# Two-layer trunk: gated delta rule, causal attention and squared-ReLU MLPs

A Trainium2 kernel in Tile, and a series of changes to it. Each change is traced through the code, then its result is given.

The kernel runs 256 tokens of width 1024 through a gated delta-rule layer, an MLP, an attention layer, a second MLP and a final norm, with the residual stream kept feature-major until the last down projection. `unit()` streams weights as 200 units of 4 KiB per partition: a DMA fills `wf`, ScalarE rounds it into `wh`, VectorE forms the remainder `wl`, and `prep` runs `LEAD` units ahead over 3, 5 and 5 slots. Each projection of streamed weights is a sum of three products of high and low halves, accumulated in a PSUM bank whose written-bits one `start` clears. `ORDER` and `ATT` fix the order in which head projections, decays, triangular inverses, softmaxes and value products are written. Tile derives all semaphores from the tile accesses, and slot counts per tag bound how far the stages overlap.

## The inputs

The reference program's inputs, by name, type and shape:

~~~text
x: float32 [1, 256, 1024]
mix_norm_g: float32 [2, 1024]
mlp_norm_g: float32 [2, 1024]
dn_w_in: float32 [1, 1024, 4112]
dn_conv_w: float32 [1, 4, 3072]
dn_a_log: float32 [1, 8]
dn_dt_bias: float32 [1, 8]
dn_out_norm_g: float32 [1, 128]
dn_w_out: float32 [1, 1024, 1024]
mb_w_in: float32 [1, 1024, 3072]
mb_w_out: float32 [1, 1024, 1024]
mlp_w_up: float32 [2, 1024, 4096]
mlp_w_down: float32 [2, 4096, 1024]
final_norm_g: float32 [1024]
~~~

## The kernel

This version passes the check below.

~~~python
from contextlib import ExitStack
import concourse.bass as bass
import concourse.tile as tile
from concourse import mybir
from concourse._compat import with_exitstack
F32 = mybir.dt.float32
F32R = mybir.dt.float32r
I32 = mybir.dt.int32
AF = mybir.ActivationFunctionType
ALU = mybir.AluOpType
PSUM = bass.MemoryType.PSUM
P = 128
T = 256
D = 1024
KT = D // P
H = 8
FF = 4 * D
NFF = FF // P
EPS = 1e-6
QSCALE = P ** -0.5
CW = 1024
NUNIT = 200
LEAD = 4
WHALF = 8
WARM = 6
NLAST = 2
NTANH = 3
RS = 3.0 / 8
LASTCUT = 256
DCUT = 512
BANKS = {"acc": 3, "kt": 1, "kk": 1, "pc": 2, "pr": 1}
ROLE = {
    "acc": "acc", "norm": "pc", "gate": "acc", "gate2": "kk", "kqt": "pr", "vt": "kt", "kk0": "pc", "kk1": "kt",
    "ogt": "kk", "inv0": "pc", "inv1": "pc", "drow0": "pc", "drow1": "pr", "rec0": "kk", "rec1": "pc", "s0":
    "kk", "s1": "pc", "ptp": "pc", "pv0": "kt", "pv1": "acc", "outa": "pr", "outb": "pc", "outc": "acc", "outd":
    "pc"
}
START = "pa 0s 1s 2s 3s ba f f w w f f ca"
ORDER = (
    "G L k0 N k5 M K0 k3 D0 k2 K2 k1 D6 D2 K3 k4 D1 K1 s0 u2 u0 D3 k6 C K4 D4 D7 u3 u1 K6 i0 k7 K5 K7 v1 "
    "s1 u4 u6 D5 u5 u7 z0 i1 v0 r0 v3 o0 v2 r1 z1 o1"
)
ATT = (
    "q0 q1 s0 q2 q3 q4 s1 t0 q6 s3 t1 q5 s6 q7 t3 s5 s4 t6 V0 s2 p0 s7 t5 V1 t7 t4 p1 t2 p2 p3 p4 p5 p6 "
    "p7"
)
DN_ORDER = [(t[0], int(t[1:])) for t in ORDER.split() if t[0] in "kvz"]
AT_ORDER = [(t[0], int(t[1:])) for t in ATT.split() if t[0] in "qV"]
MAGIC = float(0x5F3759DF)
B0 = 8
ATANH = (1.0, 0.33333158, 0.20012427, 0.13980709, 0.14087329)
HG = 4
Q = 32
C_ID, C_TRI, C_NEG, C_SUP, C_BD, C_LOW = 0, 128, 256, 384, 416, 448
C_E = C_LOW + 96
C_DIST = C_E + B0
C_N = C_DIST + 384
G_MIX0, G_MIX1, G_MLP0, G_MLP1 = 0, 8, 16, 24
G_CONV, G_OUT, G_ALOG, G_DT = 32, 128, 129, 137
G_N = 145
@with_exitstack
def trunk_kernel(ctx: ExitStack, tc: tile.TileContext, xT, wst, wba, par, con, selc, gfin, out):
    nc = tc.nc
    const = ctx.enter_context(tc.tile_pool(name="const", bufs=1))
    wpool = ctx.enter_context(tc.tile_pool(name="wpool", bufs=5))
    act = ctx.enter_context(tc.tile_pool(name="act", bufs=2))
    act.tile([P, 48], F32, tag="fill", name="fill_act", bufs=1)
    small = ctx.enter_context(tc.tile_pool(name="small", bufs=4))
    psum = ctx.enter_context(tc.tile_pool(name="psum", bufs=1, space=PSUM))
    def bank(role, shape, name):
        tag = ROLE[role]
        return psum.tile(shape, F32, tag=tag, name=name, bufs=BANKS[tag])
    sz = act.tile([P, 2, D], F32, tag="h", name="sz")
    h0 = act.tile([P, KT, T], F32, tag="h", name="h0")
    pm = const.tile([P, G_N], F32, name="pm")
    wb = sz[:, 0, :(KT + 1) * 16].rearrange("p (k c) -> p k c", c=16)
    cn = const.tile([P, C_N], F32, name="cn")
    ident = cn[:, C_ID:C_ID + P]
    tri = cn[:, C_TRI:C_TRI + P]
    ones1 = const.tile([P, 1], F32, name="ones1")
    nc.vector.memset(ones1, 1.0)
    nc.vector.memset(wb[:, KT:], 0.0)
    ring = {}
    def prep(u):
        if u >= NUNIT or u in ring:
            return
        wf = wpool.tile([P, CW], F32, tag="wf", name=f"wf{u}", bufs=3)
        wh = wpool.tile([P, CW], F32R, tag="wh", name=f"wh{u}")
        wl = wpool.tile([P, CW], F32R, tag="wl", name=f"wl{u}")
        n = 2 if u < WHALF else 1
        for i in range(n):
            s = slice(i * CW // n, (i + 1) * CW // n)
            nc.sync.dma_start(wf[:, s], wst[u, :, s])
            nc.scalar.copy(wh[:, s], wf[:, s])
            nc.vector.tensor_sub(wl[:, s], wf[:, s], wh[:, s].bitcast(F32))
        ring[u] = (wh, wl)
    cur = [0]
    def unit():
        u = cur[0]
        cur[0] += 1
        for i in range(u, u + LEAD + 1):
            prep(i)
        return ring[u]
    def mm3(o, wh, wl, xh, xl, start, stop):
        nc.tensor.matmul(o, wh, xh, start=start, stop=False, skip_group_check=True)
        nc.tensor.matmul(o, wh, xl, start=False, stop=False, skip_group_check=True)
        nc.tensor.matmul(o, wl, xh, start=False, stop=stop, skip_group_check=True)
    def mm(o, l, r, start=True, stop=True):
        nc.tensor.matmul(o, l, r, start=start, stop=stop, skip_group_check=True)
    def rsqrt(x, n, name):
        y = small.tile([P, n], I32, tag=f"nw_i{n}", name=f"{name}_i", bufs=2)
        nc.vector.tensor_scalar(y, x.bitcast(I32), -0.5, MAGIC, op0=ALU.mult, op1=ALU.add)
        y = y.bitcast(F32)
        u = small.tile([P, n], F32, tag=f"nw_u{n}", name=f"{name}_u", bufs=2)
        w = small.tile([P, n], F32, tag=f"nw_w{n}", name=f"{name}_w", bufs=2)
        y2 = small.tile([P, n], F32, tag=f"nw_y{n}", name=f"{name}_y")
        nc.vector.tensor_mul(u, y, y)
        nc.vector.tensor_mul(u, u, x)
        nc.vector.scalar_tensor_tensor(w, u, -10.0 / 3, u, op0=ALU.add, op1=ALU.mult)
        nc.vector.scalar_tensor_tensor(y2, w, 5.0, y, op0=ALU.add, op1=ALU.mult)
        nc.vector.tensor_mul(u, y2, y2)
        nc.vector.scalar_tensor_tensor(u, u, -0.5 * RS * RS, x, op0=ALU.mult, op1=ALU.mult)
        nc.vector.scalar_tensor_tensor(y2, u, 1.5, y2, op0=ALU.add, op1=ALU.mult)
        return y2
    class Norm:
        def __init__(self, name, g0):
            self.name, self.g0 = name, g0
            t = {"n0": "a", "n1": "a", "n2": "b", "n3": "b"}[name]
            self.xh = act.tile([P, KT, T], F32R, tag="xh" + t, name=f"{name}_h", bufs=1)
            self.xl = act.tile([P, KT, T], F32R, tag="xl" + t, name=f"{name}_l", bufs=1)
            self.acc = small.tile([P, 2, T], F32, tag="nacc", name=f"{name}_acc", bufs=1)
        def feed(self, h, q):
            for kt in (2 * q, 2 * q + 1):
                g = pm[:, self.g0 + kt:self.g0 + kt + 1]
                nc.scalar.activation(self.xh[:, kt, :], h[:, kt, :], AF.Copy, scale=g)
                nc.vector.scalar_tensor_tensor(self.xl[:, kt, :], h[:, kt, :], g, self.xh[:, kt, :].bitcast(F32),
                                               op0=ALU.mult, op1=ALU.subtract)
            h2 = h[:, 2 * q:2 * q + 2, :]
            if q == 0:
                nc.scalar.activation(self.acc, h2, AF.Square)
            else:
                sq = small.tile([P, 2, T], F32, tag="nsq", name=f"{self.name}_sq{q}", bufs=2)
                nc.scalar.activation(sq, h2, AF.Square)
                nc.vector.tensor_add(self.acc, self.acc, sq)
        def finish(self):
            ps = bank("norm", [P, 512], f"{self.name}_ps")
            for tt in range(2):
                for k in range(2):
                    mm(ps[:, tt:tt + 1], self.acc[:, k, tt * P:(tt + 1) * P], ones1, tt + k == 0, k == 1)
            ms = small.tile([P, 2], F32, tag="nms", name=f"{self.name}_ms")
            nc.vector.tensor_scalar(ms, ps[:, :2], 1.0 / D, EPS, op0=ALU.mult, op1=ALU.add)
            r = rsqrt(ms, 2, self.name)
            self.col = small.tile([P, 2], F32, tag="ncol", name=f"{self.name}_col", bufs=2)
            nc.vector.tensor_scalar(self.col, r, RS, None, op0=ALU.mult)
            pb = bank("norm", [P, 512], f"{self.name}_pb")
            for tt in range(2):
                mm(pb[:, tt * P:(tt + 1) * P], self.col[:, tt:tt + 1].to_broadcast([P, P]), ident)
            self.bc = small.tile([P, T], F32, tag="nbc", name=f"{self.name}_bc", bufs=2)
            nc.scalar.copy(self.bc, pb[:, :T])
    def pair(nm, name):
        ps = bank("acc", [P, 2, T], f"ps_{name}")
        for c in range(2):
            wh, wl = unit()
            for k in range(4):
                kt = 4 * c + k
                for n in range(2):
                    s = slice((k * 2 + n) * P, (k * 2 + n + 1) * P)
                    mm3(ps[:, n, :], wh[:, s], wl[:, s], nm.xh[:, kt, :], nm.xl[:, kt, :],
                        kt == 0 and n == 0, kt == KT - 1)
        return ps
    def natural(nm, name):
        pss = [bank("acc", [P, 512], f"ps_{name}_{tt}") for tt in range(2)]
        for c in range(4):
            wh, wl = unit()
            for k in range(2):
                kt = 2 * c + k
                s = slice(k * 512, (k + 1) * 512)
                for tt in range(2):
                    t = slice(tt * P, (tt + 1) * P)
                    xh, xl = nm.xh[:, kt, t], nm.xl[:, kt, t]
                    o = pss[tt]
                    mm(o, xh, wh[:, s], kt == 0, False)
                    mm(o, xh, wl[:, s], False, False)
                    mm(o, xl, wh[:, s], False, kt == KT - 1)
        return pss
    def project_out(name, oh, ol, hin, nxt):
        pss = [bank("out" + "abcd"[i], [P, 2, T], f"ps_{name}_{i}") for i in range(4)]
        def piece(hd, n, w):
            s = slice(n * P, (n + 1) * P)
            mm3(pss[n // 2][:, n % 2, :], w[0][:, s], w[1][:, s], oh[:, hd, :], ol[:, hd, :],
                hd == 0 and n % 2 == 0, hd == H - 1)
        first = H - NLAST
        for hd in range(first):
            w = unit()
            for n in range(KT):
                piece(hd, n, w)
        w = [unit() for _ in range(first, H)]
        hout = act.tile([P, KT, T], F32, tag="h", name=f"h_{name}")
        for n in range(KT):
            for k in range(H - first):
                piece(first + k, n, w[k])
            if n % 2:
                i = n // 2
                nc.vector.tensor_add(hout[:, 2 * i:2 * i + 2, :], hin[:, 2 * i:2 * i + 2, :], pss[i])
                nxt.feed(hout, i)
        return hout
    def mlp_up(hp, name, nm):
        hp.tile([P, 336], F32, tag="fill", name=f"fill_{name}")
        hh = hp.tile([P, NFF, T], F32R, name=f"hh_{name}")
        hl = hp.tile([P, NFF, T], F32R, name=f"hl_{name}")
        for i in range(NFF // 2):
            ps = pair(nm, f"up_{name}_{i}")
            if i == 0:
                nm.finish()
            r1 = hp.tile([P, 2, T], F32, tag="r1", name=f"r1_{name}_{i}", bufs=2)
            nc.vector.scalar_tensor_tensor(r1, ps, 0.0, nm.bc[:, None, :].to_broadcast([P, 2, T]),
                                           op0=ALU.max, op1=ALU.mult)
            sq = hp.tile([P, 2, T], F32, tag="sq", name=f"sq_{name}_{i}", bufs=2)
            nc.scalar.activation(sq, r1, AF.Square)
            s = slice(2 * i, 2 * i + 2)
            nc.scalar.copy(hh[:, s, :], sq)
            nc.vector.tensor_sub(hl[:, s, :], sq, hh[:, s, :].bitcast(F32))
        return hh, hl
    def mlp(name, nm, hin, nxt):
        with tc.tile_pool(name=f"hid_{name}", bufs=1) as hp:
            hh, hl = mlp_up(hp, name, nm)
            hout = act.tile([P, KT, T], F32, tag="h", name=f"h_{name}")
            for i in range(KT // 2):
                ps = bank("acc", [P, 2, T], f"ps_dn_{name}_{i}")
                for c in range(8):
                    wh, wl = unit()
                    for k in range(4):
                        kt = 4 * c + k
                        for n in range(2):
                            s = slice((k * 2 + n) * P, (k * 2 + n + 1) * P)
                            mm3(ps[:, n, :], wh[:, s], wl[:, s], hh[:, kt, :], hl[:, kt, :],
                                kt == 0 and n == 0, kt == NFF - 1)
                nc.vector.tensor_add(hout[:, 2 * i:2 * i + 2, :], hin[:, 2 * i:2 * i + 2, :], ps)
                nxt.feed(hout, i)
        return hout
    def mlp_last(nm, hin):
        with tc.tile_pool(name="hid_last", bufs=1) as hp:
            hh, hl = mlp_up(hp, "m1", nm)
            gf = hp.tile([P, D], F32, name="gf")
            nc.sync.dma_start(gf, gfin)
            hg = hp.tile([P, 2, D], F32, name="hg")
            junk = hp.tile([P, 2, 512], F32, name="junk")
            ss = small.tile([P, 2, 3], F32, tag="ssf", name="ssf", bufs=1)
            def part(tt, a, b, k, o):
                f = slice(a, b)
                nc.vector.tensor_add(hin[:, tt, f], hin[:, tt, f], o)
                nc.scalar.activation(junk[:, tt, :b - a], hin[:, tt, f], AF.Square, accum_out=ss[:, tt, k:k + 1])
            def scaled(tt, a, b):
                nc.vector.scalar_tensor_tensor(hg[:, tt, a:b], hin[:, tt, a:b], RS, gf[:, a:b],
                                               op0=ALU.mult, op1=ALU.mult)
            def store(tt):
                so = small.tile([P, 1], F32, tag="sof", name=f"sof{tt}", bufs=2)
                if tt == 0:
                    nc.vector.tensor_scalar(so, ss[:, tt, 0:1], D * EPS, None, op0=ALU.add)
                else:
                    nc.vector.scalar_tensor_tensor(so, ss[:, tt, 0:1], D * EPS, ss[:, tt, 1:2],
                                                   op0=ALU.add, op1=ALU.add)
                ms = small.tile([P, 1], F32, tag="msf", name=f"msf{tt}", bufs=2)
                nc.vector.tensor_scalar(ms, ss[:, tt, 1 + tt:2 + tt], so, 1.0 / D, op0=ALU.add, op1=ALU.mult)
                r = rsqrt(ms, 1, f"fin{tt}")
                for a, b, q in ((0, DCUT, nc.sync), (DCUT, D, nc.scalar)):
                    if a == 0:
                        nc.vector.tensor_scalar(hg[:, tt, a:b], hg[:, tt, a:b], r, None, op0=ALU.mult)
                    else:
                        nc.scalar.activation(hg[:, tt, a:b], hg[:, tt, a:b], AF.Copy, scale=r)
                    q.dma_start(out[tt, :, a:b], hg[:, tt, a:b])
            for half in range(2):
                f0 = half * 512
                pss = [bank("acc", [P, 512], f"ps_last_{half}_{tt}") for tt in range(2)]
                pse = bank("pv0", [P, 512], f"ps_last_{half}_e")
                for c in range(0, NFF, 4):
                    w = [unit(), unit()]
                    for tt in range(2):
                        for a, b in ((0, LASTCUT), (LASTCUT, 512)) if half + tt == 2 else ((0, 512),):
                            o = pse[:, :b - a] if a else pss[tt][:, :b]
                            for k in range(4):
                                kt = c + k
                                wh, wl = w[k // 2]
                                s = slice(k % 2 * 512 + a, k % 2 * 512 + b)
                                xh, xl = hh[:, kt, tt * P:(tt + 1) * P], hl[:, kt, tt * P:(tt + 1) * P]
                                mm(o, xh, wh[:, s], kt == 0, False)
                                mm(o, xh, wl[:, s], False, False)
                                mm(o, xl, wh[:, s], False, kt == NFF - 1)
                            if c == NFF - 4:
                                part(tt, f0 + a, f0 + b, half + (a > 0), o)
                                scaled(tt, f0 + a, f0 + b)
                                if half == 1 and (tt == 0 or a):
                                    store(tt)
    wu = small.tile([P, 2, T], F32, tag="nsq", name="wu", bufs=2)
    nc.vector.memset(wu[:, 0], 1.0)
    tb = small.tile([P, 1], F32, tag="tb", name="tb", bufs=1)
    nc.scalar.activation(tb, ones1, AF.Square)
    pw = bank("gate", [P, 512], "warm")
    for _ in range(WARM):
        mm(pw[:, :T], wu[:, 0, :P], wu[:, 0])
    n0 = Norm("n0", G_MIX0)
    sel = act.tile([P, B0, P], F32, tag="xhb", name="sel", bufs=1)[:, :B0 - 1, :]
    queues = {"s": nc.sync, "a": nc.scalar}
    loads = {"p": (pm, par), "b": (wb[:, :KT], wba), "c": (cn[:, :C_SUP], con[:, :C_SUP])}
    for q in range(4):
        loads[str(q)] = (h0[:, 2 * q:2 * q + 2, :], xT[:, 2 * q:2 * q + 2, :])
    nprep = nfeed = 0
    for st in START.split():
        if st == "w":
            prep(nprep)
            nprep += 1
        elif st == "f":
            n0.feed(h0, nfeed)
            nfeed += 1
        else:
            queues[st[1]].dma_start(*loads[st[0]])
    with tc.tile_pool(name="gd", bufs=2) as gd:
        gates = {}
        NEG = cn[:, C_NEG:C_NEG + P]
        SUP = cn[:, C_SUP:C_SUP + Q]
        BD = cn[:, C_BD:C_BD + Q].rearrange("p (b j) -> p b j", j=B0)
        def project_gates():
            nc.vector.tensor_mul(wb[:, :KT], wb[:, :KT],
                                 pm[:, G_MIX0:G_MIX0 + KT].unsqueeze(2).to_broadcast([P, KT, 16]))
            pb = bank("gate", [P, 512], "ba_ps")
            wf = wb.rearrange("p k c -> p (k c)")
            for kt in range(KT):
                g = slice(kt % 4 * Q, kt % 4 * Q + Q)
                mm(pb[g, :T], wf[:, kt * 16:kt * 16 + Q], h0[:, kt, :], kt < 4, kt >= 4)
            baT = gd.tile([P, T], F32, name="baT", bufs=1)
            nc.scalar.copy(baT, pb[:, :T])
            return baT
        def make_gates(baT):
            pt = bank("gate2", [P, 2, P], "ba_pt")
            for tt in range(2):
                nc.tensor.transpose(pt[:, tt, :], baT[:, tt * P:(tt + 1) * P], ident)
            ba = gd.tile([P, 2, 16], F32, name="ba", bufs=1)
            nc.vector.reduce_sum(ba, pt.rearrange("p t (g c) -> p t c g", c=Q)[:, :, :16, :], axis=mybir.AxisListType.X)
            for tt in range(2):
                nc.vector.tensor_scalar(ba[:, tt, :], ba[:, tt, :], n0.col[:, tt:tt + 1], None, op0=ALU.mult)
            def t(name):
                return gd.tile([P, 2, H], F32, name=f"gt_{name}", bufs=1)
            beta = t("beta")
            nc.scalar.activation(beta, ba[:, :, :H], AF.Tanh, scale=0.5)
            nc.vector.tensor_scalar(beta, beta, 0.5, 0.5, op0=ALU.mult, op1=ALU.add)
            u = t("u")
            nc.vector.tensor_add(u, ba[:, :, H:], pm[:, None, G_DT:G_DT + H].to_broadcast([P, 2, H]))
            e = t("e")
            nc.vector.scalar_tensor_tensor(e, u, -1.0, u, op0=ALU.mult, op1=ALU.min)
            nc.scalar.activation(e, e, AF.Exp)
            z = t("z")
            nc.vector.tensor_scalar(z, e, 2.0, None, op0=ALU.add)
            nc.vector.reciprocal(z, z)
            nc.vector.tensor_mul(z, z, e)
            z2 = t("z2")
            nc.vector.tensor_mul(z2, z, z)
            p = t("p")
            nc.vector.tensor_scalar(p, z2, ATANH[4], None, op0=ALU.mult)
            for n in (3, 2, 1):
                nc.vector.scalar_tensor_tensor(p, p, ATANH[n], z2, op0=ALU.add, op1=ALU.mult)
            nc.vector.scalar_tensor_tensor(p, p, ATANH[0], z, op0=ALU.add, op1=ALU.mult)
            nc.vector.tensor_scalar(u, u, 0.0, None, op0=ALU.max)
            nc.vector.scalar_tensor_tensor(u, p, 2.0, u, op0=ALU.mult, op1=ALU.add)
            ea = gd.tile([P, H], F32, name="ea", bufs=1)
            nc.scalar.activation(ea, pm[:, G_ALOG:G_ALOG + H], AF.Exp)
            g = t("g")
            nc.vector.scalar_tensor_tensor(g, u, -1.0, ea[:, None, :].to_broadcast([P, 2, H]),
                                           op0=ALU.mult, op1=ALU.mult)
            pc = bank("gate2", [P, 512], "gc_ps")
            mm(pc[:, :2 * H], tri, g.rearrange("p t h -> p (t h)"))
            gc = t("gc")
            nc.vector.tensor_copy(gc.rearrange("p t h -> p (t h)"), pc[:, :2 * H])
            pl = bank("gate2", [P, 512], "gl_ps")
            mm(pl[:, :H], ident[:, 127:128].to_broadcast([P, P]), gc[:, 0, :])
            ngc = t("ngc")
            nc.vector.tensor_scalar(ngc, gc, -1.0, None, op0=ALU.mult)
            ngcx = gd.tile([P, H], F32, name="ngcx", bufs=1)
            nc.vector.tensor_sub(ngcx, pl[:, :H], gc[:, 0, :])
            gates.update(beta=beta, gc=gc, ngc=ngc, ngcx=ngcx)
        DD = {}
        def head_decay(hd):
            gc, ngc, ngcx = gates["gc"], gates["ngc"], gates["ngcx"]
            grp, j = divmod(hd, HG)
            if grp not in DD:
                DD[grp] = gd.tile([P, HG, 3, P], F32, tag="g6", name=f"dx{grp}", bufs=2)
            dx = DD[grp]
            ms = gd.tile([P, 2, P], F32, tag="ms", name=f"ms{hd}")
            prow = bank(f"drow{hd % 2}", [P, 3, P], f"row{hd}")
            for tt in range(2):
                nc.vector.tensor_scalar(ms[:, tt, :], NEG, gc[:, tt, hd:hd + 1], None, op0=ALU.add)
                nc.tensor.transpose(prow[:, tt, :], ms[:, tt, :], ident)
            nc.tensor.transpose(prow[:, 2, :], gc[:, 1, hd:hd + 1].to_broadcast([P, P]), ident)
            for tt in range(2):
                nc.scalar.activation(dx[:, j, tt, :], prow[:, tt, :], AF.Exp, bias=ngc[:, tt, hd:hd + 1])
            nc.scalar.activation(dx[:, j, 2, :], prow[:, 2, :], AF.Exp, bias=ngcx[:, hd:hd + 1])
        cins = [gd.tile([P, 2, T + 3], F32, name=f"cin{i}", bufs=1) for i in range(2)]
        for cin in cins:
            nc.gpsimd.memset(cin, 0.0)
        ncin = [0]
        def conv(ps, cols, name):
            cin = cins[ncin[0] % 2]
            ncin[0] += 1
            nc.vector.tensor_mul(cin[:, :, 3:], ps, n0.bc[:, None, :].to_broadcast([P, 2, T]))
            y = gd.tile([P, 2, T], F32, tag="y", name=f"y_{name}")
            for i in range(2):
                w = [pm[:, G_CONV + 4 * cols[i] + j:G_CONV + 4 * cols[i] + j + 1] for j in range(4)]
                nc.scalar.activation(y[:, i, :], cin[:, i, 0:T], AF.Copy, scale=w[0])
                for j in range(1, 4):
                    nc.vector.scalar_tensor_tensor(y[:, i, :], cin[:, i, j:j + T], w[j], y[:, i, :],
                                                   op0=ALU.mult, op1=ALU.add)
            return y
        KQ, SS, UA, RHO, RI, PP, XT, RV, OO, MM = ({} for _ in range(10))
        def group(grp):
            if grp in SS:
                return
            SS[grp] = small.tile([P, HG, 2, 2], F32, tag="ss", name=f"ss{grp}", bufs=2)
            pool, tag = (act, "xlb") if grp == 0 else (gd, "kq")
            KQ[grp] = pool.tile([P, HG, 2, 2, P], F32, tag=tag, name=f"kq{grp}", bufs=1)
            UA[grp] = gd.tile([P, HG, 3, 2, P], F32, tag="ua", name=f"ua{grp}")
        def do_kq(hd, ps):
            grp, j = divmod(hd, HG)
            group(grp)
            y = conv(ps, (8 + hd, hd), f"kq{hd}")
            a = KQ[grp][:, j]
            ya, ao = y.rearrange("p i (t c) -> p i t c", t=2), a.rearrange("p t i c -> p i t c")
            if hd < NTANH:
                t = gd.tile([P, 2, T], F32, tag="yy", name=f"th{hd}")
                nc.scalar.activation(t, y, AF.Tanh, scale=0.5)
                for i in range(2):
                    nc.vector.scalar_tensor_tensor(a[:, :, i, :], t[:, i, :].rearrange("p (t c) -> p t c", t=2), 1.0,
                                                   ya[:, i], op0=ALU.add, op1=ALU.mult)
            else:
                nc.scalar.activation(ao, ya, AF.Silu)
            pt = bank("kqt", [P, 4, P], f"kqt{hd}")
            sc = 0.5 if hd < NTANH else 1.0
            for i in range(4):
                nc.tensor.transpose(pt[:, i, :], a[:, i // 2, i % 2, :], ident)
            for i in range(4):
                nc.scalar.activation(pt[:, i, :], pt[:, i, :], AF.Square, scale=sc,
                                     accum_out=SS[grp][:, j, i // 2, i % 2:i % 2 + 1])
        def do_scales(grp):
            ss = SS[grp].rearrange("p h t i -> p (h t i)")
            nc.vector.tensor_scalar(ss, ss, EPS, None, op0=ALU.add)
            r = rsqrt(ss, 4 * HG, f"r{grp}").rearrange("p (h t i) -> p h t i", t=2, i=2)
            nt = min(max(NTANH - grp * HG, 0), HG)
            p = small.tile([P, HG, 2], F32, tag="p", name=f"p{grp}", bufs=2)
            v = small.tile([P, HG, 2], F32, tag="ri", name=f"ri{grp}", bufs=2)
            q = small.tile([P, HG, 2], F32, tag="rq", name=f"rq{grp}", bufs=2)
            beta = gates["beta"][:, :, grp * HG:(grp + 1) * HG].rearrange("p t h -> p h t")
            for h, f in ((slice(0, nt), 2.0), (slice(nt, HG), 1.0)):
                if h.start == h.stop:
                    continue
                rk = r[:, h, :, 0]
                nc.vector.scalar_tensor_tensor(p[:, h], rk, (RS / f) ** 2, rk, op0=ALU.mult, op1=ALU.mult)
                nc.vector.tensor_mul(p[:, h], p[:, h], beta[:, h])
                nc.vector.scalar_tensor_tensor(v[:, h], SS[grp][:, h, :, 0], RS * f, rk, op0=ALU.mult, op1=ALU.mult)
                nc.vector.tensor_scalar(q[:, h], r[:, h, :, 1], QSCALE * RS / f, None, op0=ALU.mult)
            PP[grp], RI[grp], RHO[grp] = p, v, q
        def do_ua(hd):
            grp, j = divmod(hd, HG)
            a, dx, p, ua = KQ[grp][:, j], DD[grp], PP[grp], UA[grp]
            p0 = bank("kk0", [P, 2, 2, P], f"kk0_{hd}")
            mm(p0.rearrange("p a b c -> p (a b c)"), a[:, 0, 0, :], a.rearrange("p a b c -> p (a b c)"))
            p1 = bank("kk1", [P, 2, P], f"kk1_{hd}")
            mm(p1.rearrange("p b c -> p (b c)"), a[:, 1, 0, :], a[:, 1].rearrange("p b c -> p (b c)"))
            for i, (src, tt) in enumerate(((p0[:, 0], 0), (p1, 1), (p0[:, 1], 0))):
                nc.vector.scalar_tensor_tensor(ua[:, j, i], src, p[:, j, tt:tt + 1],
                                               dx[:, j, i:i + 1, :].to_broadcast([P, 2, P]),
                                               op0=ALU.mult, op1=ALU.mult)
        def do_inv(grp):
            ua, n, role = UA[grp], 2 * HG, f"inv{grp}"
            quads = [slice(k, k + Q) for k in range(0, P, Q)]
            def at(u, r, c):
                return ua[r, u // 2, u % 2, 0, c]
            xt = gd.tile([P, n, P], F32, tag="xt", name=f"xt{grp}")
            xy = gd.tile([P, n, 2 * Q], F32, tag="yy", name=f"xy{grp}")
            x64, yc = xy[:2 * Q], xy[2 * Q:]
            nc.gpsimd.memset(xt, 0.0)
            nc.gpsimd.memset(x64, 0.0)
            uc = gd.tile([P, n, B0], F32, tag="uc", name=f"uc{grp}")
            t = gd.tile([P, HG, 2, Q], F32, tag="xd", name=f"t{grp}", bufs=1)
            for e in quads:
                nc.vector.tensor_mul(t[e], ua[e, :, 0:2, 0, e], SUP[e, None, None, :].to_broadcast([Q, HG, 2, Q]))
            t = t.rearrange("p h t j -> p (h t) j")
            nc.vector.tensor_add(uc, t[:, :, :B0], t[:, :, B0:2 * B0])
            for k in range(2 * B0, Q, B0):
                nc.vector.tensor_add(uc, uc, t[:, :, k:k + B0])
            xc = gd.tile([P, n, B0], F32, tag="xc", name=f"xc{grp}")
            nc.vector.tensor_copy(xc, cn[:, None, C_E:C_E + B0].to_broadcast([P, n, B0]))
            for j in range(B0 - 1, 0, -1):
                w = B0 - j
                pb = bank(role, [P, n, w], f"sb{grp}_{j}")
                mm(pb, sel[:, j - 1, :], xc[:, :, j:])
                m = gd.tile([P, n, B0], F32, tag="sm", name=f"sm{grp}_{j}")
                nc.vector.tensor_mul(m[:, :, :w], pb, uc[:, :, j:j + 1].to_broadcast([P, n, w]))
                nc.vector.tensor_sub(xc[:, :, j:], xc[:, :, j:], m[:, :, :w])
            xdt = gd.tile([P, n, Q], F32, tag="xdt", name=f"xdt{grp}", bufs=1)
            nc.vector.tensor_mul(xdt.rearrange("p n (b j) -> p n b j", j=B0),
                                 xc[:, :, None, :].to_broadcast([P, n, Q // B0, B0]),
                                 BD[:, None].to_broadcast([P, n, Q // B0, B0]))
            xd = gd.tile([P, n, Q], F32, tag="xd", name=f"xd{grp}", bufs=1)
            nc.vector.transpose(xd, xdt)
            b, k = B0, 0
            while b < Q:
                py = bank(role, [P, n, Q], f"py{grp}{b}")
                for u in range(n):
                    for e in quads:
                        mm(py[e, u, :], at(u, e, e), xd[e, u, :])
                y = gd.tile([P, n, Q], F32, tag="ya", name=f"y{grp}{b}", bufs=1)
                nc.vector.tensor_mul(y, py, cn[:, None, C_LOW + Q * k:C_LOW + Q * (k + 1)].to_broadcast([P, n, Q]))
                pd = bank(role, [P, n, Q], f"pd{grp}{b}")
                for u in range(n):
                    for e in quads:
                        mm(pd[e, u, :], y[e, u, :], xdt[e, u, :])
                nc.vector.tensor_sub(xdt, xdt, pd)
                nc.vector.transpose(xd, xdt)
                b, k = 2 * b, k + 1
            for e in quads:
                nc.vector.tensor_copy(xt[e, :, e], xdt[e])
            for e in quads[:2]:
                nc.vector.tensor_copy(x64[e, :, e], xd[e])
            py = bank(role, [P, n, Q], f"py{grp}{b}")
            y = gd.tile([P, n, Q], F32, tag="ya", name=f"y{grp}{b}", bufs=1)
            for i in (0, 2):
                e, f = quads[i], quads[i + 1]
                for u in range(n):
                    mm(py[f, u, :], at(u, e, f), xd[e, u, :])
            nc.scalar.copy(y[quads[1]], py[quads[1]])
            nc.scalar.copy(y[quads[3]], py[quads[3]])
            e, f = quads[:2]
            pd = bank(role, [P, n, Q], f"pd{grp}{b}")
            for i in (2, 0):
                e, f = quads[i], quads[i + 1]
                for u in range(n):
                    mm(pd[e, u, :], y[f, u, :], xdt[f, u, :])
            for i in (0, 2):
                e, f = quads[i], quads[i + 1]
                nc.vector.tensor_scalar(xt[e, :, f], pd[e], -1.0, None, op0=ALU.mult)
                if i == 0:
                    nc.vector.transpose(x64[f, :, e], xt[e, :, f])
            e, f = slice(0, 2 * Q), slice(2 * Q, P)
            ns = 2
            for q in range(ns):
                g = slice(q * n // ns, (q + 1) * n // ns)
                py = bank(role, [P, n // ns, 2 * Q], f"py{grp}{2 * b}{q}")
                for u in range(g.start, g.stop):
                    mm(py[f, u - g.start, :], at(u, e, f), x64[:, u, :])
                nc.vector.tensor_copy(yc[:, g], py[f])
            for q in range(ns):
                g = slice(q * n // ns, (q + 1) * n // ns)
                pd = bank(role, [P, n // ns, 2 * Q], f"pd{grp}{2 * b}{q}")
                for u in range(g.start, g.stop):
                    mm(pd[e, u - g.start, :], yc[:, u, :], xt[f, u, f])
                nc.vector.tensor_scalar(xt[e, g, f], pd[e], -1.0, None, op0=ALU.mult)
            XT[grp] = xt
        def do_v(k):
            grp, k = divmod(k, 2)
            if grp not in RV:
                RV[grp] = gd.tile([P, HG, 3, P], F32, tag="g6", name=f"rv{grp}", bufs=2)
            rv = RV[grp]
            hd = grp * HG + 2 * k
            ps = pair(n0, f"v{hd}")
            y = conv(ps, (16 + hd, 17 + hd), f"v{hd}")
            nc.scalar.activation(y, y, AF.Silu)
            pt = bank("vt", [P, 2, 2, P], f"vt{hd}")
            for j in range(2):
                for tt in range(2):
                    nc.tensor.transpose(pt[:, j, tt, :], y[:, j, tt * P:(tt + 1) * P], ident)
            for j in range(2):
                for tt in range(2):
                    nc.scalar.activation(rv[:, 2 * k + j, tt, :], pt[:, j, tt, :], AF.Copy,
                                         scale=RI[grp][:, 2 * k + j, tt:tt + 1])
        def do_rec(grp):
            ua, xt, rv = UA[grp], XT[grp], RV[grp]
            w = gd.tile([P, HG, 2, P], F32, tag="w", name=f"w{grp}", bufs=1)
            r1 = gd.tile([P, HG, P], F32, tag="og", name=f"rr1_{grp}")
            pw = bank(f"rec{grp}", [P, HG, P], f"pw0_{grp}")
            for j in range(HG):
                mm(pw[:, j, :], xt[:, 2 * j, :], rv[:, j, 0, :])
            nc.vector.tensor_copy(w[:, :, 0, :], pw)
            pc = bank(f"rec{grp}", [P, HG, P], f"pc_{grp}")
            for j in range(HG):
                mm(pc[:, j, :], ua[:, j, 2, 0, :], w[:, j, 0, :])
            nc.vector.tensor_sub(r1, rv[:, :, 1, :], pc)
            pw1 = bank(f"rec{grp}", [P, HG, P], f"pw1_{grp}")
            for j in range(HG):
                mm(pw1[:, j, :], xt[:, 2 * j + 1, :], r1[:, j, :])
            nc.vector.tensor_copy(w[:, :, 1, :], pw1)
            o = gd.tile([P, HG, 2, P], F32, tag="o", name=f"o{grp}")
            f2 = small.tile([P, HG, 2], F32, tag="gf", name=f"gf{grp}", bufs=2)
            for q in range(2):
                po = bank(f"rec{grp}", [P, 2, 2, P], f"po_{grp}{q}")
                for k in range(2):
                    j = 2 * q + k
                    mm(po[:, k, 0, :], ua[:, j, 0, 1, :], w[:, j, 0, :], k == 0, True)
                    mm(po[:, k, 1, :], ua[:, j, 2, 1, :], w[:, j, 0, :], False, False)
                    mm(po[:, k, 1, :], ua[:, j, 1, 1, :], w[:, j, 1, :], False, True)
                h2 = slice(2 * q, 2 * q + 2)
                nc.vector.tensor_copy(o[:, h2], po)
                m = small.tile([P, 2, 2], F32, tag="m", name=f"m{grp}{q}", bufs=2)
                for k in range(2):
                    for tt in range(2):
                        junk = gd.tile([P, P], F32, tag="junk", name=f"jo{grp}{q}{k}{tt}", bufs=1)
                        nc.scalar.activation(junk, po[:, k, tt, :], AF.Square, accum_out=m[:, k, tt:tt + 1])
                rq = RHO[grp][:, h2]
                v = small.tile([P, 2, 2], F32, tag="gv", name=f"gv{grp}{q}", bufs=2)
                nc.vector.tensor_mul(v, rq, rq)
                nc.vector.scalar_tensor_tensor(v, v, 1.0 / P, m, op0=ALU.mult, op1=ALU.mult)
                nc.vector.tensor_scalar(v, v, EPS, None, op0=ALU.add)
                f = rsqrt(v.rearrange("p h t -> p (h t)"), 4, f"on{grp}{q}").rearrange("p (h t) -> p h t", t=2)
                nc.vector.scalar_tensor_tensor(f2[:, h2], f, RS, rq, op0=ALU.mult, op1=ALU.mult)
            OO[grp], MM[grp] = o, f2
        def do_z(grp):
            pss = natural(n0, f"z{grp}")
            for tt in range(2):
                nc.scalar.activation(sz[:, tt, grp * 512:(grp + 1) * 512], pss[tt], AF.Silu,
                                     scale=n0.col[:, tt:tt + 1])
        def do_gate(grp, oh, ol):
            o, f2 = OO[grp], MM[grp]
            for q in range(2):
                og = gd.tile([P, 2, 2, P], F32, tag="og", name=f"og{grp}{q}")
                pt = bank("ogt", [P, 2, 2, P], f"ogt{grp}{q}")
                for k in range(2):
                    j = 2 * q + k
                    for tt in range(2):
                        nc.vector.scalar_tensor_tensor(og[:, k, tt, :], o[:, j, tt, :], f2[:, j, tt:tt + 1],
                                                       sz[:, tt, (grp * HG + j) * P:(grp * HG + j + 1) * P],
                                                       op0=ALU.mult, op1=ALU.mult)
                        nc.tensor.transpose(pt[:, k, tt, :], og[:, k, tt, :], ident)
                go = pm[:, G_OUT:G_OUT + 1]
                s = slice(grp * HG + 2 * q, grp * HG + 2 * q + 2)
                p2 = pt.rearrange("p k t c -> p k (t c)")
                nc.scalar.activation(oh[:, s, :], p2, AF.Copy, scale=go)
                nc.vector.scalar_tensor_tensor(ol[:, s, :], p2, go, oh[:, s, :].bitcast(F32),
                                               op0=ALU.mult, op1=ALU.subtract)
        OH = []
        kqps = {}
        for tok in ORDER.split():
            c, n = tok[0], int(tok[1:] or 0)
            if c == "G":
                baT = project_gates()
            elif c == "N":
                n0.finish()
            elif c == "M":
                make_gates(baT)
            elif c == "D":
                head_decay(n)
            elif c == "L":
                nc.sync.dma_start(sel, selc)
            elif c == "C":
                nc.sync.dma_start(cn[:, C_SUP:], con[:, C_SUP:])
            elif c == "k":
                kqps[n] = pair(n0, f"kq{n}")
            elif c == "K":
                do_kq(n, kqps[n])
            elif c == "s":
                do_scales(n)
            elif c == "u":
                do_ua(n)
            elif c == "i":
                do_inv(n)
            elif c == "v":
                do_v(n)
            elif c == "z":
                do_z(n)
            elif c == "r":
                do_rec(n)
            elif c == "o":
                if not OH:
                    OH.append(act.tile([P, H, T], F32R, tag="xhb", name="gd_oh", bufs=1))
                    OH.append(act.tile([P, H, T], F32R, tag="xlb", name="gd_ol", bufs=1))
                do_gate(n, *OH)
        oh, ol = OH
        n1 = Norm("n1", G_MLP0)
        h1 = project_out("g", oh, ol, h0, n1)
    n2 = Norm("n2", G_MIX1)
    h2 = mlp("m0", n1, h1, n2)
    with tc.tile_pool(name="at", bufs=2) as at:
        qk, PT = {}, {}
        dist = cn[:, C_DIST:C_DIST + 384]
        def do_qk(hd):
            ps = pair(n2, f"qk{hd}")
            if hd == 0:
                n2.finish()
            a = at.tile([P, 2, T], F32, tag="qk", name=f"qk{hd}", bufs=3)
            nc.vector.tensor_mul(a, ps, n2.bc[:, None, :].to_broadcast([P, 2, T]))
            qk[hd] = a
        PR = {}
        def do_soft(hd):
            a = qk[hd]
            sl = 2.0 ** (-8.0 * (hd + 1) / H)
            ps = bank(f"s{hd % 2}", [P, 384], f"s{hd}")
            mm(ps[:, 0:P], a[:, 0, 0:P], a[:, 1, 0:P])
            mm(ps[:, P:384], a[:, 0, P:T], a[:, 1, :])
            lg = at.tile([P, 384], F32, tag="lg", name=f"lg{hd}")
            nc.vector.scalar_tensor_tensor(lg, dist, sl / QSCALE, ps, op0=ALU.mult, op1=ALU.add)
            mx = small.tile([P, 2], F32, tag="mx", name=f"mx{hd}")
            nc.vector.reduce_max(mx[:, 0:1], lg[:, 0:P], axis=mybir.AxisListType.X)
            nc.vector.reduce_max(mx[:, 1:2], lg[:, P:384], axis=mybir.AxisListType.X)
            nc.vector.tensor_scalar(mx, mx, -QSCALE, None, op0=ALU.mult)
            pr = at.tile([P, 384], F32, tag="pr", name=f"pr{hd}", bufs=3)
            sm = small.tile([P, 2], F32, tag="sm", name=f"sm{hd}")
            nc.scalar.activation(pr[:, 0:P], lg[:, 0:P], AF.Exp, bias=mx[:, 0:1], scale=QSCALE, accum_out=sm[:, 0:1])
            nc.scalar.activation(pr[:, P:384], lg[:, P:384], AF.Exp, bias=mx[:, 1:2], scale=QSCALE,
                                 accum_out=sm[:, 1:2])
            nc.vector.reciprocal(sm, sm)
            nc.vector.tensor_scalar(pr[:, 0:P], pr[:, 0:P], sm[:, 0:1], None, op0=ALU.mult)
            nc.vector.tensor_scalar(pr[:, P:384], pr[:, P:384], sm[:, 1:2], None, op0=ALU.mult)
            PR[hd] = pr
        def do_pt(hd):
            pr = PR[hd]
            pt = bank("ptp", [P, 384], f"ptp{hd}")
            for i in range(3):
                nc.tensor.transpose(pt[:, i * P:(i + 1) * P], pr[:, i * P:(i + 1) * P], ident)
            t = at.tile([P, 384], F32, tag="pt", name=f"pt{hd}", bufs=8)
            nc.vector.tensor_copy(t, pt)
            PT[hd] = t
        vn = at.tile([P, 2, D], F32, name="vn", bufs=1)
        def do_vn(half):
            pss = natural(n2, f"vn{half}")
            for tt in range(2):
                nc.scalar.activation(vn[:, tt, half * 512:(half + 1) * 512], pss[tt], AF.Copy,
                                     scale=n2.col[:, tt:tt + 1])
        ah = act.tile([P, H, T], F32R, tag="xha", name="at_oh", bufs=1)
        al = act.tile([P, H, T], F32R, tag="xla", name="at_ol", bufs=1)
        def do_pv(hd):
            t = PT[hd]
            po = bank(f"pv{hd % 2}", [P, T], f"pv{hd}")
            v = slice(hd * P, (hd + 1) * P)
            mm(po, vn[:, 0, v], t[:, 0:T], True, False)
            mm(po[:, P:T], vn[:, 1, v], t[:, T:384], False, True)
            nc.vector.tensor_copy(ah[:, hd, :], po)
            nc.vector.tensor_sub(al[:, hd, :], po, ah[:, hd, :].bitcast(F32))
        for tok in ATT.split():
            {"q": do_qk, "s": do_soft, "t": do_pt, "V": do_vn, "p": do_pv}[tok[0]](int(tok[1:]))
        n3 = Norm("n3", G_MLP1)
        h3 = project_out("a", ah, al, h2, n3)
    hN = act.tile([P, 2, KT, P], F32, tag="h", name="hN")
    for tt in range(2):
        for q in range(2):
            pt = bank(f"pv{q}", [P, 4, P], f"hNt{tt}{q}")
            for i in range(4):
                nc.tensor.transpose(pt[:, i, :], h3[:, 4 * q + i, tt * P:(tt + 1) * P], ident)
            nc.vector.tensor_copy(hN[:, tt, 4 * q:4 * q + 4, :], pt)
    mlp_last(n3, hN.rearrange("p t k c -> p t (k c)"))
def _constants():
    import numpy as np
    c = np.zeros((P, C_N), np.float32)
    i, j = np.arange(P)[:, None], np.arange(P)[None, :]
    c[:, C_ID:C_ID + P] = i == j
    c[:, C_TRI:C_TRI + P] = i <= j
    low = np.float32(-1e30)
    c[:, C_NEG:C_NEG + P] = np.where(j <= i, 0, low)
    r, s = i % Q, np.arange(Q)[None, :]
    c[:, C_SUP:C_SUP + Q] = (r < s) & (r // B0 == s // B0)
    c[:, C_BD:C_BD + Q] = r // B0 == s // B0
    for n, b in enumerate(x for x in (B0, 2 * B0, 4 * B0) if x < Q):
        c[:, C_LOW + Q * n:C_LOW + Q * (n + 1)] = (r // b % 2 == 1) & (s // b == r // b - 1)
    c[:, C_E:C_E + B0] = i % B0 == np.arange(B0)[None, :]
    c[:, C_DIST:C_DIST + P] = np.where(j <= i, j - i, low)
    k = np.arange(T)[None, :]
    c[:, C_DIST + P:C_DIST + P + T] = np.where(k <= i + P, k - (i + P), low)
    return c
def _selectors():
    import numpy as np
    i, j = np.arange(P)[:, None], np.arange(P)[None, :]
    s = [(i // B0 == j // B0) & (i % B0 == n) for n in range(1, B0)]
    return np.ascontiguousarray(np.stack(s, axis=1).astype(np.float32))
def _pairs(w, cols, k=KT):
    import numpy as np
    w = w.reshape(k, P, -1, P)
    return [np.stack([w[:, :, a], w[:, :, b]], axis=2).transpose(1, 0, 2, 3).reshape(P, -1) for a, b in cols]
def _stream(dn_in, dn_out, mb_in, mb_out, up, down):
    import numpy as np
    cs = []
    def split(a):
        return [a[:, i:i + CW] for i in range(0, a.shape[1], CW)]
    def nat(w):
        for half in range(w.shape[1] // 512):
            a = w[:, half * 512:(half + 1) * 512].reshape(-1, P, 512).transpose(1, 0, 2).reshape(P, -1)
            cs.extend(split(a))
    def rows(w):
        a = w.reshape(KT, P, KT, P).transpose(1, 0, 2, 3).reshape(P, -1)
        cs.extend(split(a))
    def ffn(i):
        for a in _pairs(up[i], [(2 * n, 2 * n + 1) for n in range(NFF // 2)]):
            cs.extend(split(a))
        if i == 1:
            nat(down[i])
            return
        for a in _pairs(down[i], [(2 * n, 2 * n + 1) for n in range(KT // 2)], NFF):
            cs.extend(split(a))
    qkv, z = dn_in[:, :3 * D], dn_in[:, 3 * D:4 * D]
    for c, n in DN_ORDER:
        if c == "z":
            nat(z[:, n * 512:(n + 1) * 512])
        else:
            cols = (8 + n, n) if c == "k" else (16 + 2 * n, 17 + 2 * n)
            cs.extend(split(_pairs(qkv, [cols])[0]))
    rows(dn_out)
    ffn(0)
    for c, n in AT_ORDER:
        if c == "V":
            nat(mb_in[:, 2 * D + n * 512:2 * D + (n + 1) * 512])
        else:
            cs.extend(split(_pairs(mb_in, [(n, 8 + n)])[0]))
    rows(mb_out)
    ffn(1)
    return np.ascontiguousarray(np.stack(cs))
def kernel(x, mix_norm_g, mlp_norm_g, dn_w_in, dn_conv_w, dn_a_log, dn_dt_bias, dn_out_norm_g, dn_w_out,
           mb_w_in, mb_w_out, mlp_w_up, mlp_w_down, final_norm_g):
    import numpy as np
    import concourse.bacc as bacc
    from concourse.bass_utils import run_bass_kernel_spmd
    def cols(v):
        return v.reshape(-1, P).T
    f = [np.asarray(a) for a in (x, dn_w_in, dn_w_out, mb_w_in, mb_w_out, mlp_w_up, mlp_w_down)]
    x_, wi, wo, mi, mo, up, dn = f
    xT = np.ascontiguousarray(x_[0].T.reshape(KT, P, T).transpose(1, 0, 2))
    wst = _stream(wi[0], wo[0], mi[0], mo[0], up, dn)
    wba = np.ascontiguousarray(wi[0][:, 4 * D:].reshape(KT, P, 16).transpose(1, 0, 2))
    mg, lg, fg = np.asarray(mix_norm_g), np.asarray(mlp_norm_g), np.asarray(final_norm_g)
    cw = np.asarray(dn_conv_w)[0].reshape(4, 24, P).transpose(2, 1, 0).reshape(P, 96)
    rep = [np.broadcast_to(np.asarray(a)[0][None, :], (P, H)) for a in (dn_a_log, dn_dt_bias)]
    par = np.ascontiguousarray(np.concatenate(
        [cols(mg[0]), cols(mg[1]), cols(lg[0]), cols(lg[1]), cw,
         np.asarray(dn_out_norm_g)[0][:, None], *rep], axis=1))
    arrays = {"in_x": xT, "in_w": wst, "in_ba": wba, "in_par": par, "in_con": _constants(), "in_sel": _selectors(),
              "in_g": np.ascontiguousarray(np.broadcast_to(fg[None, :], (P, D)))}
    nc = bacc.Bacc("TRN2", target_bir_lowering=False, num_devices=1)
    args = [nc.dram_tensor(n, a.shape, mybir.dt.from_np(a.dtype), kind="ExternalInput").ap()
            for n, a in arrays.items()]
    args.append(nc.dram_tensor("out_0", (2, P, D), F32, kind="ExternalOutput").ap())
    with tile.TileContext(nc) as tc:
        trunk_kernel(tc, *args)
    r = run_bass_kernel_spmd(nc, [arrays], core_ids=[0])
    got = np.asarray(r.results[0]["out_0"])
    return np.ascontiguousarray(got.reshape(1, T, D))
~~~

## The check

Each version is built for the chip and then run in the instruction-level simulator with its race detector on. The run must end, and the outputs must be finite and agree with the reference within bounds. A version can fail by a data race (a PSUM bank conflict among them), a semaphore race, a deadlock, NaN or inf, wrong values, a read of memory that it has not written, or a refusal by the build. The simulator fills memory that was never written with NaN and refuses most reads of bytes that still belong to an earlier tile. Tile gives a tile its slot at its first write; tiles of one tag take their slots in the order in which the code first writes them, while other ready work may be reordered; a deadlock over slots is found when the kernel is built.

## Change 1, to the kernel above

This one passes the check and is taken as given; later changes start from it.

~~~diff
--- before.py
+++ after.py
@@ -101,9 +101,10 @@
         for i in range(u, u + LEAD + 1):
             prep(i)
         return ring[u]
-    def mm3(o, wh, wl, xh, xl, start, stop):
+    def mm3(o, wh, wl, xh, xl, start, stop, cut=False):
         nc.tensor.matmul(o, wh, xh, start=start, stop=False, skip_group_check=True)
-        nc.tensor.matmul(o, wh, xl, start=False, stop=False, skip_group_check=True)
+        for s in (slice(0, P), slice(P, T)) if cut else (slice(0, T),):
+            nc.tensor.matmul(o[:, s], wh, xl[:, s], start=False, stop=False, skip_group_check=True)
         nc.tensor.matmul(o, wl, xh, start=False, stop=stop, skip_group_check=True)
     def mm(o, l, r, start=True, stop=True):
         nc.tensor.matmul(o, l, r, start=start, stop=stop, skip_group_check=True)
~~~

## Change 2, on top of change 1

~~~diff
--- before.py
+++ after.py
@@ -158,7 +158,7 @@
                 mm(pb[:, tt * P:(tt + 1) * P], self.col[:, tt:tt + 1].to_broadcast([P, P]), ident)
             self.bc = small.tile([P, T], F32, tag="nbc", name=f"{self.name}_bc", bufs=2)
             nc.scalar.copy(self.bc, pb[:, :T])
-    def pair(nm, name):
+    def pair(nm, name, cut=False):
         ps = bank("acc", [P, 2, T], f"ps_{name}")
         for c in range(2):
             wh, wl = unit()
@@ -167,7 +167,7 @@
                 for n in range(2):
                     s = slice((k * 2 + n) * P, (k * 2 + n + 1) * P)
                     mm3(ps[:, n, :], wh[:, s], wl[:, s], nm.xh[:, kt, :], nm.xl[:, kt, :],
-                        kt == 0 and n == 0, kt == KT - 1)
+                        kt == 0 and n == 0, kt == KT - 1, cut and (kt, n) == (2, 0))
         return ps
     def natural(nm, name):
         pss = [bank("acc", [P, 512], f"ps_{name}_{tt}") for tt in range(2)]
@@ -186,11 +186,11 @@
         return pss
     def project_out(name, oh, ol, hin, nxt):
         pss = [bank("out" + "abcd"[i], [P, 2, T], f"ps_{name}_{i}") for i in range(4)]
+        first = H - NLAST
         def piece(hd, n, w):
             s = slice(n * P, (n + 1) * P)
             mm3(pss[n // 2][:, n % 2, :], w[0][:, s], w[1][:, s], oh[:, hd, :], ol[:, hd, :],
-                hd == 0 and n % 2 == 0, hd == H - 1)
-        first = H - NLAST
+                hd == 0 and n % 2 == 0, hd == H - 1, (hd, n) in ((2, 1), (first - 1, 1), (first, 1)))
         for hd in range(first):
             w = unit()
             for n in range(KT):
@@ -210,7 +210,7 @@
         hh = hp.tile([P, NFF, T], F32R, name=f"hh_{name}")
         hl = hp.tile([P, NFF, T], F32R, name=f"hl_{name}")
         for i in range(NFF // 2):
-            ps = pair(nm, f"up_{name}_{i}")
+            ps = pair(nm, f"up_{name}_{i}", i in (2, 4))
             if i == 0:
                 nm.finish()
             r1 = hp.tile([P, 2, T], F32, tag="r1", name=f"r1_{name}_{i}", bufs=2)
@@ -277,18 +277,25 @@
                 for c in range(0, NFF, 4):
                     w = [unit(), unit()]
                     for tt in range(2):
-                        for a, b in ((0, LASTCUT), (LASTCUT, 512)) if half + tt == 2 else ((0, 512),):
-                            o = pse[:, :b - a] if a else pss[tt][:, :b]
+                        for a, b in ((0, LASTCUT), (LASTCUT, 512)):
+                            own = half + tt == 2 and a > 0
+                            o = pse[:, :b - a] if own else pss[tt][:, a:b]
                             for k in range(4):
                                 kt = c + k
                                 wh, wl = w[k // 2]
                                 s = slice(k % 2 * 512 + a, k % 2 * 512 + b)
                                 xh, xl = hh[:, kt, tt * P:(tt + 1) * P], hl[:, kt, tt * P:(tt + 1) * P]
-                                mm(o, xh, wh[:, s], kt == 0, False)
-                                mm(o, xh, wl[:, s], False, False)
+                                mm(o, xh, wh[:, s], kt == 0 and (own or a == 0), False)
+                                if (kt, tt, a) == (1, 0, 0):
+                                    mm(o[:, :P], xh, wl[:, s.start:s.start + P], False, False)
+                                    mm(o[:, P:], xh, wl[:, s.start + P:s.stop], False, False)
+                                else:
+                                    mm(o, xh, wl[:, s], False, False)
                                 mm(o, xl, wh[:, s], False, kt == NFF - 1)
-                            if c == NFF - 4:
-                                part(tt, f0 + a, f0 + b, half + (a > 0), o)
+                            if c == NFF - 4 and (a or half + tt == 2):
+                                if half + tt < 2:
+                                    a, o = 0, pss[tt]
+                                part(tt, f0 + a, f0 + b, half + (1 if own else 0), o)
                                 scaled(tt, f0 + a, f0 + b)
                                 if half == 1 and (tt == 0 or a):
                                     store(tt)
~~~

The change passes `cut` to selected `mm3` calls and splits every column block of `mlp_last` at `LASTCUT`, joining the two ranges again before `part` except in the last block. Two things are to be checked: whether each `pss[tt]` bank receives `start` once, before any sum that must survive, and whether `part` and `store` run once per range with the right `ss` column after reassigning `a`.

For `half + tt < 2` both ranges lie in the single bank `pss[tt]`. The first `mm` carries `kt == 0 and (own or a == 0)`, so `start` comes once, with columns 0 to 255, and clears the bits of all 512. Columns 256 to 511 follow with `kt == 0` and no `start`, find clear bits, overwrite, and add from then on. In the last block `own` sends the second range to `pse`, a bank of its own with its own `start`. Every cut product splits a matmul that has `start=False`, into 128 and 128 columns.

`part` runs at `c == NFF - 4` when `a or half + tt == 2`. In half 0 that is only `a == 256`; `a, o = 0, pss[tt]` makes it columns 0 to 511 into `ss` column 0. In half 1, `tt == 0` sums 512 to 1023 into column 1, and `store(0)` reads columns 0 and 1. For `tt == 1`, 512 to 767 go into column 1 without a store, then 768 to 1023 into column 2, and `store(1)` reads all three. Each range is summed and stored once.

Verdict: it passes the check.

Result: the version passed the check.

## Change 3, on top of change 1

~~~diff
--- before.py
+++ after.py
@@ -158,7 +158,7 @@
                 mm(pb[:, tt * P:(tt + 1) * P], self.col[:, tt:tt + 1].to_broadcast([P, P]), ident)
             self.bc = small.tile([P, T], F32, tag="nbc", name=f"{self.name}_bc", bufs=2)
             nc.scalar.copy(self.bc, pb[:, :T])
-    def pair(nm, name):
+    def pair(nm, name, cut=False):
         ps = bank("acc", [P, 2, T], f"ps_{name}")
         for c in range(2):
             wh, wl = unit()
@@ -167,7 +167,7 @@
                 for n in range(2):
                     s = slice((k * 2 + n) * P, (k * 2 + n + 1) * P)
                     mm3(ps[:, n, :], wh[:, s], wl[:, s], nm.xh[:, kt, :], nm.xl[:, kt, :],
-                        kt == 0 and n == 0, kt == KT - 1)
+                        kt == 0 and n == 0, kt == KT - 1, cut and (kt, n) == (2, 0))
         return ps
     def natural(nm, name):
         pss = [bank("acc", [P, 512], f"ps_{name}_{tt}") for tt in range(2)]
@@ -186,11 +186,11 @@
         return pss
     def project_out(name, oh, ol, hin, nxt):
         pss = [bank("out" + "abcd"[i], [P, 2, T], f"ps_{name}_{i}") for i in range(4)]
+        first = H - NLAST
         def piece(hd, n, w):
             s = slice(n * P, (n + 1) * P)
             mm3(pss[n // 2][:, n % 2, :], w[0][:, s], w[1][:, s], oh[:, hd, :], ol[:, hd, :],
-                hd == 0 and n % 2 == 0, hd == H - 1)
-        first = H - NLAST
+                hd == 0 and n % 2 == 0, hd == H - 1, (hd, n) in ((2, 1), (first - 1, 1), (first, 1)))
         for hd in range(first):
             w = unit()
             for n in range(KT):
@@ -210,7 +210,7 @@
         hh = hp.tile([P, NFF, T], F32R, name=f"hh_{name}")
         hl = hp.tile([P, NFF, T], F32R, name=f"hl_{name}")
         for i in range(NFF // 2):
-            ps = pair(nm, f"up_{name}_{i}")
+            ps = pair(nm, f"up_{name}_{i}", i in (2, 4))
             if i == 0:
                 nm.finish()
             r1 = hp.tile([P, 2, T], F32, tag="r1", name=f"r1_{name}_{i}", bufs=2)
@@ -277,8 +277,9 @@
                 for c in range(0, NFF, 4):
                     w = [unit(), unit()]
                     for tt in range(2):
-                        for a, b in ((0, LASTCUT), (LASTCUT, 512)) if half + tt == 2 else ((0, 512),):
-                            o = pse[:, :b - a] if a else pss[tt][:, :b]
+                        for a, b in ((0, LASTCUT), (LASTCUT, 512)):
+                            own = half + tt == 2 and a > 0
+                            o = pse[:, :b - a] if own else pss[tt][:, a:b]
                             for k in range(4):
                                 kt = c + k
                                 wh, wl = w[k // 2]
@@ -300,7 +301,8 @@
     for _ in range(WARM):
         mm(pw[:, :T], wu[:, 0, :P], wu[:, 0])
     n0 = Norm("n0", G_MIX0)
-    sel = act.tile([P, B0, P], F32, tag="xhb", name="sel", bufs=1)[:, :B0 - 1, :]
+    xb = act.tile([P, 2, KT * T], F32, tag="xb", name="xb", bufs=1)
+    sel = xb[:, 0, :(B0 - 1) * P].rearrange("p (j c) -> p j c", c=P)
     queues = {"s": nc.sync, "a": nc.scalar}
     loads = {"p": (pm, par), "b": (wb[:, :KT], wba), "c": (cn[:, :C_SUP], con[:, :C_SUP])}
     for q in range(4):
@@ -415,8 +417,10 @@
             if grp in SS:
                 return
             SS[grp] = small.tile([P, HG, 2, 2], F32, tag="ss", name=f"ss{grp}", bufs=2)
-            pool, tag = (act, "xlb") if grp == 0 else (gd, "kq")
-            KQ[grp] = pool.tile([P, HG, 2, 2, P], F32, tag=tag, name=f"kq{grp}", bufs=1)
+            if grp == 0:
+                KQ[grp] = xb[:, 1].rearrange("p (h t i c) -> p h t i c", t=2, i=2, c=P)
+            else:
+                KQ[grp] = gd.tile([P, HG, 2, 2, P], F32, tag="kq", name=f"kq{grp}", bufs=1)
             UA[grp] = gd.tile([P, HG, 3, 2, P], F32, tag="ua", name=f"ua{grp}")
         def do_kq(hd, ps):
             grp, j = divmod(hd, HG)
~~~

The change passes `cut` to selected `mm3` calls, splits every `mlp_last` block at `LASTCUT`, and moves `sel` and the first `KQ` group into a new tile `xb`. Two things are to be checked: whether `xb` fits in SBUF beside every pool open during its life, and whether `start` on the second range of `pss[tt]` leaves the first range's partial sums accumulating.

Per partition, `const` holds 4.28 KiB, `wpool` 13 slots of 4 KiB (52), `small` 10.69, and `act` 48.19: two `h` slots, `xha`, `xla`, `xhb`, `xlb` at 8 KiB each, and `fill`. That is 115.16 KiB. `xb` is 2 × 2048 × 4 bytes, 16 KiB under a new tag in `act`, open for the whole kernel. It frees nothing, because `n2` still needs `xhb` and `xlb`. The sum is 131.16 KiB, and the Trainium skill's SBUF page gives about 208 KiB usable, so about 76.8 remain.

In `gd`, `ua` takes 24, `g6` 12, `kq`, `xt` and `o` 8 each, `y`, `yy`, `og` and `w` 4 each, and the two `cin` 4.06. These 80.06 KiB already exceed the rest; with the small tags `gd` needs 88.81. `kq` stays, since group 1 uses it. The pool cannot be placed.

The `kt == 0` start of the second range is a second fault: it clears the first range's bits, so `kt == 4` overwrites its sums. Only a run would meet it, and the build stops earlier.

Verdict: the build refuses it.

Result: the version was refused by the build.

~~~text
ValueError: Not enough space for pool "gd" with 88.8125 kb per partition, max_allocated=0 in MemoryType.SB. There was 76.6875 kb per partition left
  Pool allocated at kernel.py:320
  line 840, in kernel: trunk_kernel(tc, *args)
~~~

## Change 4, on top of change 1

~~~diff
--- before.py
+++ after.py
@@ -158,7 +158,7 @@
                 mm(pb[:, tt * P:(tt + 1) * P], self.col[:, tt:tt + 1].to_broadcast([P, P]), ident)
             self.bc = small.tile([P, T], F32, tag="nbc", name=f"{self.name}_bc", bufs=2)
             nc.scalar.copy(self.bc, pb[:, :T])
-    def pair(nm, name):
+    def pair(nm, name, cut=False):
         ps = bank("acc", [P, 2, T], f"ps_{name}")
         for c in range(2):
             wh, wl = unit()
@@ -167,7 +167,7 @@
                 for n in range(2):
                     s = slice((k * 2 + n) * P, (k * 2 + n + 1) * P)
                     mm3(ps[:, n, :], wh[:, s], wl[:, s], nm.xh[:, kt, :], nm.xl[:, kt, :],
-                        kt == 0 and n == 0, kt == KT - 1)
+                        kt == 0 and n == 0, kt == KT - 1, cut and (kt, n) == (2, 0))
         return ps
     def natural(nm, name):
         pss = [bank("acc", [P, 512], f"ps_{name}_{tt}") for tt in range(2)]
@@ -186,11 +186,11 @@
         return pss
     def project_out(name, oh, ol, hin, nxt):
         pss = [bank("out" + "abcd"[i], [P, 2, T], f"ps_{name}_{i}") for i in range(4)]
+        first = H - NLAST
         def piece(hd, n, w):
             s = slice(n * P, (n + 1) * P)
             mm3(pss[n // 2][:, n % 2, :], w[0][:, s], w[1][:, s], oh[:, hd, :], ol[:, hd, :],
-                hd == 0 and n % 2 == 0, hd == H - 1)
-        first = H - NLAST
+                hd == 0 and n % 2 == 0, hd == H - 1, (hd, n) in ((2, 1), (first - 1, 1), (first, 1)))
         for hd in range(first):
             w = unit()
             for n in range(KT):
@@ -210,7 +210,7 @@
         hh = hp.tile([P, NFF, T], F32R, name=f"hh_{name}")
         hl = hp.tile([P, NFF, T], F32R, name=f"hl_{name}")
         for i in range(NFF // 2):
-            ps = pair(nm, f"up_{name}_{i}")
+            ps = pair(nm, f"up_{name}_{i}", i in (2, 4))
             if i == 0:
                 nm.finish()
             r1 = hp.tile([P, 2, T], F32, tag="r1", name=f"r1_{name}_{i}", bufs=2)
@@ -277,8 +277,9 @@
                 for c in range(0, NFF, 4):
                     w = [unit(), unit()]
                     for tt in range(2):
-                        for a, b in ((0, LASTCUT), (LASTCUT, 512)) if half + tt == 2 else ((0, 512),):
-                            o = pse[:, :b - a] if a else pss[tt][:, :b]
+                        for a, b in ((0, LASTCUT), (LASTCUT, 512)):
+                            own = half + tt == 2 and a > 0
+                            o = pse[:, :b - a] if own else pss[tt][:, a:b]
                             for k in range(4):
                                 kt = c + k
                                 wh, wl = w[k // 2]
~~~

The change passes `cut` to selected `mm3` calls and splits every column block of `mlp_last` at `LASTCUT`, with both ranges in `pss[tt]` except in the last block. Two things are to be checked: whether `part` and `store` see complete sums of squares in the right `ss` columns, and whether the `start` at `kt == 0` of the second range preserves the first range's accumulation in that bank.

`part` is called with column `half + (a > 0)`. Half 0 now writes `ss` columns 0 and 1, and half 1 writes column 1 again and then column 2. `store(0)` adds only columns 0 and 1, so its sum is incomplete. Moreover `if half == 1 and (tt == 0 or a)` holds for `tt == 0` at `a == 0` too, so `store(0)` is called after the first range.

At `c == 0` the range 256 to 511 starts with `kt == 0` after columns 0 to 255 have summed `kt` 0 to 3. That start clears the bank's bits, and `kt == 4` overwrites the four terms. This gives wrong but finite values, which only the final comparison sees.

The early store is met first. In half 1, `c == 28`, `scaled(0, 512, 768)` has written `hg` up to column 767. `store(0)` then runs `nc.scalar.activation` over `hg[:, 0, 512:1024]`, while the write of 768 to 1023 comes one pass later. Those 256 columns have had no write in the life of `hg`, so the read meets bytes that still belong to a tile of an earlier pool.

Verdict: it reads memory that it has not written, or goes out of bounds.

Result: the version read memory that it had not written, or went out of bounds.

~~~text
RuntimeError: Attempt to read data for sbuf tensor hg_7051 (id: 856) accessed memory that's potentially conflicting with
  - o0_1896 (line 591, id: 206)
~~~
